# A change to a kernel

A Trainium2 kernel in raw Bass. Each change is traced through the code before it is run; then its result is given, and at the end why.

## The inputs

From the reference program:

~~~python
D_MODEL = 1024
BATCH = 1
SEQ = 512
DEPTH = 1
CTX_LEN = 256
GRID_W = 64
N_MOD = 6
POOL_WINDOWS = (2, 4, 8, 16)
N_POOL_GROUPS = len(POOL_WINDOWS)
POOL_GROUP_DIM = D_MODEL // 8
D_POOL = N_POOL_GROUPS * POOL_GROUP_DIM
HEAD_DIM = 64
N_HEADS = D_MODEL // HEAD_DIM
D_RWKV = N_HEADS * HEAD_DIM
N_DIR = 2
LORA_W = 64
LORA_A = 64
LORA_G = 128
SHORT_CONV = 3
D_CONV = 3 * D_RWKV + N_DIR * LORA_W + N_DIR * LORA_A + LORA_G
N_BRANCHES = 2
D_IN = D_POOL + D_CONV + N_BRANCHES * D_MODEL
GN_EPS = 64e-5
RMS_EPS = 1e-6
DECAY_OFFSET = 0.5
N_GROUPS = 4
EXPERTS_PER_GROUP = 8
N_EXPERTS = N_GROUPS * EXPERTS_PER_GROUP
TOP_K = 2
D_EXPERT = D_MODEL // 4
kernel_name = 'hybrid_pool_rwkv7_hmoe_dit'
_drawn_inputs = setup_inputs
def setup_inputs(seed: int = 0) -> dict:
    key = jax.random.key(seed)
    ks = iter(jax.random.split(key, 40))
    L = DEPTH
    def nrm(shape, scale):
        return jax.random.normal(next(ks), shape, jnp.float32) * scale
    conv_base = jnp.array([0.25, 0.5, 0.25], jnp.float32)[None, :, None]
    return {
        'x': nrm((BATCH, SEQ, D_MODEL), 1.0),
        'c': nrm((BATCH, D_MODEL), 1.0),
        'ctx': nrm((BATCH, CTX_LEN, D_MODEL), 1.0),
        'c_ctx': nrm((D_MODEL,), 1.0),
        'ada_w': nrm((L, D_MODEL, N_MOD * D_MODEL), 0.5 * D_MODEL ** -0.5),
        'ada_b': nrm((L, N_MOD * D_MODEL), 0.02),
        'norm_gains': 1.0 + nrm((L, 4, D_MODEL), 0.05),
        'w_in': nrm((L, D_MODEL, D_IN), D_MODEL ** -0.5),
        'conv_w': conv_base + nrm((L, SHORT_CONV, D_CONV), 0.05),
        'pool_w': nrm((L, N_POOL_GROUPS, POOL_GROUP_DIM, POOL_GROUP_DIM), POOL_GROUP_DIM ** -0.5),
        'pool_scale': 1.0 + nrm((L, D_POOL), 0.05),
        'pool_proj': nrm((L, D_POOL, D_MODEL), D_POOL ** -0.5),
        'w0': jax.random.uniform(next(ks), (L, N_DIR, D_RWKV), jnp.float32, -6.0, 0.0),
        'w2': nrm((L, N_DIR, LORA_W, D_RWKV), 0.1),
        'a0': nrm((L, N_DIR, D_RWKV), 0.5),
        'a2': nrm((L, N_DIR, LORA_A, D_RWKV), 0.1),
        'g2': nrm((L, LORA_G, D_RWKV), LORA_G ** -0.5),
        'k_k': 0.85 + nrm((L, D_RWKV), 0.05),
        'k_a': 1.0 + nrm((L, D_RWKV), 0.05),
        'r_k': nrm((L, N_HEADS, HEAD_DIM), 0.1),
        'lnx_w': 1.0 + nrm((L, D_RWKV), 0.05),
        'lnx_b': nrm((L, D_RWKV), 0.02),
        'rwkv_proj': nrm((L, D_RWKV, D_MODEL), D_RWKV ** -0.5),
        'w_out': nrm((L, D_MODEL, D_MODEL), D_MODEL ** -0.5),
        'router_group_w': nrm((L, D_MODEL, N_GROUPS), D_MODEL ** -0.5),
        'router_group_b': nrm((L, N_GROUPS), 0.01),
        'router_expert_w': nrm((L, D_MODEL, N_EXPERTS), D_MODEL ** -0.5),
        'router_expert_b': nrm((L, N_EXPERTS), 0.01),
        'expert_w_gate': nrm((L, N_EXPERTS, D_MODEL, D_EXPERT), D_MODEL ** -0.5),
        'expert_w_up': nrm((L, N_EXPERTS, D_MODEL, D_EXPERT), D_MODEL ** -0.5),
        'expert_w_down': nrm((L, N_EXPERTS, D_EXPERT, D_MODEL), D_EXPERT ** -0.5),
    }
def setup_inputs(seed=0):
    import zlib
    import numpy as np
    out = dict(_drawn_inputs(seed))
    spreads = {}
    factors = {'lnx_b': 3.52}
    for name, (base, spread) in spreads.items():
        noise = np.random.default_rng([zlib.crc32(name.encode()), seed]).standard_normal(out[name].shape)
        drawn = base * np.exp(spread * noise) if base else spread * noise
        out[name] = __import__('jax').numpy.asarray(drawn.astype(out[name].dtype))
    for name, factor in factors.items():
        out[name] = (out[name] * factor).astype(out[name].dtype)
    return out
~~~

## The kernel

This version passes the check below. Parts that the changes do not touch are left out, as marked.

~~~python
from contextlib import ExitStack
import concourse.bass as bass
import numpy as np
from concourse import mybir
F32 = mybir.dt.float32
U32 = mybir.dt.uint32
I32 = mybir.dt.int32
ALU = mybir.AluOpType
ACT = mybir.ActivationFunctionType
AX = mybir.AxisListType
ds = bass.ds
P = 128
D = 1024
KT = D // P
SEQ, CTX = 512, 256
# ... lines 16 to 20 left out
GRID_W = 64
WINDOWS = (2, 4, 8, 16)
NG, EPG, NE = 4, 8, 32
# ... lines 24 to 46 left out
def pool_table():
    rows = SEQ // GRID_W
# ... lines 49 to 58 left out
def flat(ap, at, n):
    names = "abcdefg"[:len(ap.shape)]
    return ap.rearrange(f"{' '.join(names)} -> ({' '.join(names)})")[ds(at, n)]
class Order:
    def __init__(self, sem, names):
        self.sem, self.names = sem, names
        self.at = {n: k + 1 + len(names) for k, n in enumerate(names)}
# ... lines 66 to 72 left out
    def value(self, name, i=0, back=0):
        return i * len(self.names) + (self.at[name] - back * len(self.names))
def begin(nc, g, I, lr_w, lr_loaded):
    NT, NF, H = TOK // P, 2 * D // 512, 32
    with ExitStack() as ctx:
        sb = lambda n, s, d=F32: ctx.enter_context(nc.sbuf_tensor(n, s, d))
        sem = lambda n: ctx.enter_context(nc.semaphore(n))
        xs, st = g["space"].rearrange("p (t n) -> p t n", n=D), sb("x_stat", [P, 4, NT])
        spare = g["bonus"][:, :, :].rearrange("p k t -> p (k t)")
        xn, sq = spare[:, 0:2 * D].rearrange("p (u n) -> p u n", u=2), spare[:, 2 * D:3 * D]
        rows = spare[:, 3 * D:4 * D].rearrange("p (q n) -> p q n", q=NF // 2)
# ... lines 84 to 88 left out
        pt = ctx.enter_context(nc.psum_tensor("mod_pt", [P, 2, 4, P], F32))
        x_loaded, w_loaded = [sem(f"x_loaded{t}") for t in range(NT)], [sem(f"ada_first{n}") for n in range(NF)]
        c_loaded, small = sem("c_loaded"), sem("small")
        sig_s, lhs_s, summed, meaned, root_s, normed, turned, raw_s = (sem(f"bg_{n}") for n in ("sig", "lhs", "summed", "meaned", "root", "normed", "turned", "raw"))
        mod_s, rows_s, cols_s, ready = sem("bg_mod"), sem("bg_rows"), sem("bg_cols"), sem("bg_ready")
        hT, mod = g["hT"], g["mod"]
        with nc.Block() as block:
            @block.sync
            def _(sp):
                sp.dma_start(cvec[:, :, :], I["cvecs"]).then_inc(c_loaded, 16)
                for t in range(NT):
                    src = I["ctx"][t * P:t * P + P, :] if t < CTX // P else I["x"][(t - 2) * P:(t - 1) * P, :]
                    sp.dma_start(xs[:, t, :], src).then_inc(x_loaded[t], 16)
                sp.dma_start(g["masks"][:, :, :], I["masks"]).then_inc(small, 16)
                sp.dma_start(g["chan"][:, :], I["chan"]).then_inc(small, 16)
                sp.dma_start(bias[:, :], I["ada_b"][:, 0:2 * D]).then_inc(small, 16)
                for n in range(NF):
                    sp.dma_start(w[:, n, :, :], I["ada_w"][n]).then_inc(w_loaded[n], 16)
                sp.dma_start(lr_w[:, :, :, :], I["w_lr"]).then_inc(lr_loaded, 16)
# ... lines 108 to 129 left out
            def _(dve):
# ... lines 131 to 147 left out
                for q in range(NF // 2):
                    dve.wait_ge(cols_s, q + 1)
                    for h in range(2):
                        for v in range(2):
                            at = 2 * H * h + H * v
# ... lines 153 to 187 left out
def low_rank_inputs(nc, g, I, w, wl, first_loads):
    with ExitStack() as ctx:
        sb = lambda n, s, d=F32: ctx.enter_context(nc.sbuf_tensor(n, s, d))
        sem = lambda n: ctx.enter_context(nc.semaphore(n))
# ... lines 192 to 197 left out
            def _(sp):
                first_loads(sp)
            @block.tensor
            def _(pe):
                pe.wait_ge(wl, 16)
                for j in range(3):
                    for part, (a, n) in enumerate(((CTX, SEQ), (0, CTX))):
                        if j == 2 and part == 1:
                            continue
                        for k in range(KT):
                            last = pe.matmul(ps[j][part][:, 0:n], w[:, j, k, :], hT[:, k, a:a + n], start=(k == 0), stop=(k == KT - 1))
                    last.then_inc(mm, 1)
            @block.vector
            def _(dve):
                for j in range(3):
                    dve.wait_ge(mm, j + 1)
                    tap = lambda q: chan[:, 16 + 3 * j + q:17 + 3 * j + q]
                    for part, (a, n) in enumerate(((CTX, SEQ), (0, CTX))):
                        if j == 2 and part == 1:
                            continue
                        s = ps[j][part]
                        dve.tensor_scalar(y[:, j, a:a + n], s[:, 0:n], tap(1), None, ALU.mult)
                        dve.drain()
                        dve.scalar_tensor_tensor(out=y[:, j, a + 1:a + n], in0=s[:, 0:n - 1], scalar=tap(0), in1=y[:, j, a + 1:a + n], op0=ALU.mult, op1=ALU.add)
                        dve.drain()
                        dve.scalar_tensor_tensor(out=y[:, j, a:a + n - 1], in0=s[:, 1:n], scalar=tap(2), in1=y[:, j, a:a + n - 1], op0=ALU.mult, op1=ALU.add)
                        dve.drain()
                    dve.drain().then_inc(cv, 1)
                dve.tensor_copy(xa[:, :], y[:, 1, :])
            @block.scalar
            def _(act):
                act.wait_ge(cv, 1)
                act.activation(xw[:, :], y[:, 0, :], ACT.Tanh)
                act.wait_ge(cv, 3)
                act.activation(xg[:, :], y[:, 2, CTX:TOK], ACT.Sigmoid)
def prepare_buffers(nc, ctx):
    sb = lambda n, s: ctx.enter_context(nc.sbuf_tensor(n, s, F32))
    return sb("pr_w", [P, 2, PREPW]), sb("pr_par", [P, 2, NPAR]), [ctx.enter_context(nc.semaphore(f"pr_wl{u}")) for u in range(2)]
def prepare(nc, g, I, w, par, wload):
    with ExitStack() as ctx:
        sb = lambda n, s, d=F32: ctx.enter_context(nc.sbuf_tensor(n, s, d))
        sem = lambda n: ctx.enter_context(nc.semaphore(n))
# ... lines 240 to 262 left out
        stored = [sem("pr_st0"), sem("pr_st1")]
# ... lines 264 to 273 left out
        def body(u):
            return w[:, u, :].rearrange("p (j n) -> p j n", n=P), lambda q: par[:, u, q:q + 1]
        with nc.Block() as block:
            @block.sync
            def _(sp):
# ... lines 279 to 281 left out
                def store(m, mt):
                    sp.wait_ge(dve_s, dve_o.value("conv_v", m))
                    sp.dma_start(g["v_dram"].rearrange("c p m t -> p c (m t)")[:, :, ds(mt, C)],
                                 v[:, :].rearrange("p (c t) -> p c t", t=C)).then_inc(vstored, 16)
# ... lines 286 to 411 left out
            def _(pool):
                pool_o.start(pool)
                with pool.Fori(0, KT // 2) as i:
                    for u in range(2):
                        m = i * 2 + u
                        rate = rates[:, u, :, :]
                        pool.wait_ge(dve_s, dve_o.value("kraw", m))
                        for d in range(2):
                            pool.wait_ge(act_s, act_o.value(f"sig_a{d}", m))
                            pool.tensor_tensor(kd[:, d, :], rate[:, d, :], k_ka[:, :], ALU.mult)
                            pool.drain()
                            pool_o.done(f"kd{d}", pool.tensor_tensor(kd[:, d, :], kd[:, d, :], k_rest[:, :], ALU.add))
# ... lines 424 to 512 left out
def recurrence(nc, g):
    Q = KT // 2
    OWN = (slice(0, HD), slice(HD, P))
# ... lines 516 to 540 left out
    with ExitStack() as ctx:
        sem = lambda nm: ctx.enter_context(nc.semaphore(nm))
        sb = lambda nm, s: ctx.enter_context(nc.sbuf_tensor(f"rc_{nm}", [P, 2] + s, F32))
# ... lines 544 to 560 left out
        def slot(stage, i, d):
            return bank[:, unit_at[(stage, i, d)] % 4, :, :]
        with nc.Block() as block:
            @block.sync
            def _(sp):
                NY = P * KT * C
# ... lines 567 to 573 left out
                def store(i):
                    sp.wait_ge(dve_s, dve_at[("Y", i, 0)])
                    at = (chunk_of(0, i) - CTX_CHUNKS) * NY
                    sp.dma_start(g["y_chunks"][0:1, at:at + NY].rearrange("a (p n) -> (a p) n", p=P),
                                 yc[i % 2][:, :, :, :].rearrange("p q s t -> p (q s t)")).then_inc(y_stored[i % 2], 16)
# ... lines 579 to 597 left out
            def _(pe):
# ... lines 599 to 611 left out
                def operands(i, part):
# ... lines 613 to 615 left out
                    for j in range(Q):
                        p = part % 2 * Q + j
                        for b in range(2):
                            at = OWN[b]
# ... lines 620 to 627 left out
                def state_products(i, d):
                    u, w = i % 2, 2 * C if i >= CTX_CHUNKS else C
                    out = begin("P", i, d)
                    to = lambda q, s, b: out[OWN[b], q // 2, (q % 2 * 2 + s) * P:(q % 2 * 2 + s) * P + w]
# ... lines 632 to 642 left out
                def across(stage, i, d, lhs, rhs, there):
                    out = begin(stage, i, d)
                    for q in range(Q):
                        for s in range(2):
                            for b in range(2):
                                at, to, k = (OWN[s], OWN[b], s) if there else (OWN[b], OWN[s], b)
# ... lines 649 to 754 left out
            def _(act):
                act.wait_ge(g["u_made"], SEQ // P)
                act.activation(g["u"][:, SEQ // P - 1, :], bank[:, 3, 0, :], ACT.Copy).then_inc(g["u_read"], 1)
                for s, i, d in UNITS:
# ... lines 759 to 763 left out
                    if s == "Z":
                        w, at = 2 * C if i >= CTX_CHUNKS else C, d % 2 * Q
# ... lines 766 to 813 left out
            def _(dve):
# ... lines 815 to 818 left out
                for s, i, d in by_dve:
# ... lines 820 to 824 left out
                    if s == "T1":
# ... lines 826 to 828 left out
                        for side in range(2):
                            at = OWN[side]
# ... lines 831 to 855 left out
def pool_buffers(nc, ctx):
    sb = lambda n, s: ctx.enter_context(nc.sbuf_tensor(n, s, F32))
    space = sb("pl_w_box", [P, KT * D])
    return {"space": space, "pw": sb("pl_pw", [P, 4, P]), "box": space[:, :].rearrange("p (j t n) -> p j t n", j=4, n=SEQ),
            "w_out": space[:, :].rearrange("p (k n) -> p k n", k=KT), "pw_loaded": ctx.enter_context(nc.semaphore("pl_pw_loaded")),
            "boxed": [ctx.enter_context(nc.semaphore(f"pl_box{j}")) for j in range(4)]}
def read_out(nc, g, I, ry, py, merged, pb, later, next_loads):
    with ExitStack() as ctx:
        sb = lambda n, s, d=F32: ctx.enter_context(nc.sbuf_tensor(n, s, d))
        sem = lambda n: ctx.enter_context(nc.semaphore(n))
        NT = SEQ // P
# ... lines 867 to 879 left out
        gate, gated = sem("ro_gates"), sem("ro_gated")
        chan = g["chan"]
        N = 2 * KT
        with nc.Block() as block:
            @block.sync
            def _(sp):
                box = lambda j: sp.dma_start(pb["box"][:, j, :, :], I["pool_box"][j]).then_inc(pb["boxed"][j], 16)
                box(0)
                sp.dma_start(y0[:, :, :, :].rearrange("p c k t -> p c (k t)"),
                             g["y_chunks"][0:1, :].rearrange("a (c p n) -> (a p) c n", c=LAT_CHUNKS, p=P)).then_inc(y_loaded, 16)
                sp.dma_start(pb["pw"][:, :, :], I["pool_w"]).then_inc(pb["pw_loaded"], 16)
                sp.dma_start(g2[:, :], I["g2"]).then_inc(loaded, 16)
                for j in range(1, 4):
                    box(j)
                next_loads(sp)
            @block.tensor
            def _(pe):
# ... lines 897 to 910 left out
                for j in range(N + 5):
# ... lines 912 to 925 left out
                    if j >= 6 and j % 2 == 0:
# ... lines 927 to 931 left out
                        pe.matmul(gates[:, :], g2[:, k * P:k * P + P], g["xg"][:, :], start=True, stop=True).then_inc(gate, 1)
            @block.scalar
            def _(act):
                def read_pool(n):
                    j = n // 2
                    act.wait_ge(pool_made, n + 1)
                    if n % 2 == 0:
                        act.activation(diff[:, j, :], pooled[:, :], ACT.Copy).then_inc(pool_read, 1)
                    else:
                        act.activation(py[:, j, :], pooled[:, :], ACT.Copy, scale=chan[:, 41 + j:42 + j]).then_inc(pool_read, 1)
                read_pool(0)
                for j in range(N + 2):
# ... lines 944 to 948 left out
                    if j >= 2:
                        t = j - 2
                        if t % 2 == 1:
# ... lines 952 to 958 left out
                            act.activation(two, two, ACT.Exp, scale=-0.5).then_inc(rs_s, 2)
# ... lines 960 to 962 left out
            def _(dve):
                dve.tensor_scalar(b2[:, :], chan[:, 33:41], 2.0, None, ALU.mult)
                for j in range(N + 5):
# ... lines 966 to 968 left out
                    if j >= 5:
# ... lines 970 to 973 left out
                        if t % 2 == 1:
# ... lines 975 to 983 left out
                            dve.wait_ge(gate, k + 1)
                            dve.tensor_tensor(out, out, gates[:, :], ALU.mult).then_inc(gated, 1)
MG = 2 * KT + 4 + KT
def merge_buffers(nc, ctx):
    return ctx.enter_context(nc.sbuf_tensor("mg_w", [P, 2, MG, P], F32)), [ctx.enter_context(nc.semaphore(f"mg_loaded{u}")) for u in range(2)]
def merge(nc, g, I, py, ry, merged, w, loaded, next_loads):
    NR, HK = 4 * D // 512, KT // 2
    with ExitStack() as ctx:
        sb = lambda n, s, d=F32: ctx.enter_context(nc.sbuf_tensor(n, s, d))
        sem = lambda n: ctx.enter_context(nc.semaphore(n))
        sig = sb("mg_sig", [P, 2, 2, SEQ])
        acc, brow = sb("mg_acc", [P, 2, 512]), sb("mg_brow", [1, 2, 512])
# ... lines 996 to 1002 left out
        with nc.Block() as block:
# ... lines 1004 to 1026 left out
            def _(pe):
                def rest(n, bank):
                    pe.wait_ge(half_read, 2 * n + 2)
                    pe.matmul(bank[0:32, :], g["mask"]("ones")[:, 0:32], acc[:, n % 2, :], start=True, stop=True).then_inc(row_s, 1)
                for m in range(KT):
# ... lines 1032 to 1037 left out
                    for j, (name, w0, n, src) in enumerate((("gp", 0, KT, None), ("gr", KT, KT, None), ("pp", 2 * KT, 4, py), ("rp", 2 * KT + 4, KT, ry))):
# ... lines 1039 to 1042 left out
                            rhs = hT[:, k, CTX:TOK] if src is None else src[:, k, :]
                            last = pe.matmul(ps[u][j][:, :], w[:, u, w0 + k, :], rhs, start=(k == 0), stop=(k == n - 1))
# ... lines 1045 to 1054 stand in the diff
                    u = m % 2
                    if m >= 2:
                        act.wait_ge(merged_s, m - 1)
                    for k, name in enumerate(("gp", "gr")):
                        act.wait_ge(made[name], m + 1)
                        act.activation(sig[:, u, k, :], ps[u][k][:, :], ACT.Sigmoid).then_inc(opened, 1)
# ... lines 1061 to 1090 left out
def project_out(nc, g, I, merged, x1, logits, w, w_loaded, ew, wl):
    NT = SEQ // P
    with ExitStack() as ctx:
        sb = lambda n, s, d=F32: ctx.enter_context(nc.sbuf_tensor(n, s, d))
        sem = lambda n: ctx.enter_context(nc.semaphore(n))
        spare = g["bonus"][:, :, :].rearrange("p k t -> p (k t)")
        rows, sq = spare[:, 0:3 * D].rearrange("p (a n) -> p a n", a=3), spare[:, 3 * D:4 * D]
# ... lines 1098 to 1103 left out
        pt = ctx.enter_context(nc.psum_tensor("po_pt", [P, KT, P], F32))
# ... lines 1105 to 1110 left out
        with nc.Block() as block:
            @block.sync
            def _(sp):
                sp.dma_start(rw[:, :, :], I["router_w"]).then_inc(loaded, 16)
                sp.dma_start(rb[:, :], I["router_b"]).then_inc(loaded, 16)
                sp.dma_start(rows[:, :, :].rearrange("p a n -> p (a n)"), g["mod_rows"][:, 0:3 * D].to_broadcast([P, 3 * D])).then_inc(loaded, 16)
                for j in range(2):
                    sp.dma_start(gains[:, j, :], I["gains"][j:j + 1, :].to_broadcast([P, D])).then_inc(loaded, 16)
                for t in range(NT):
                    sp.dma_start(x1[:, t, :], I["x"][t * P:t * P + P, :]).then_inc(xload, 16)
                for u in range(EARLY):
                    load_expert(sp, I, ew[u], wl[u], u * P * EXPERT_W)
                for t in range(NT):
                    sp.wait_ge(dve_x, t + 1)
                    sp.dma_start(g["x1_dram"][t * P:t * P + P, :], x1[:, t, :]).then_inc(x1st, 16)
                    sp.wait_ge(dve_f, t + 1)
                    sp.dma_start(g["f_dram"][t * P:t * P + P, :], f[:, t % 2, :]).then_inc(fst[t % 2], 16)
                for u in range(2):
                    sp.wait_ge(fst[u], NT // 2 * 16)
                sp.wait_ge(x1st, NT * 16)
# ... lines 1131 to 1161 left out
            def _(act):
                for t in range(NT):
                    act.wait_ge(pe_m, t + 1)
                    act.activation(sq[:, :], ps[t % 2][:, :], ACT.Square, accum_out=st[:, t, 0:1])
                    act.drain().then_inc(act_sum, 1)
                    act.wait_ge(dve_mean, 2 * t + 1)
                    act.activation(st[:, t, 2:3], st[:, t, 1:2], ACT.Sqrt).then_inc(act_root, 1)
                    act.wait_ge(dve_x, t + 1)
                    act.activation(sq[:, :], x1[:, t, :], ACT.Square, accum_out=st[:, t, 4:5])
                    act.drain().then_inc(act_sum, 1)
                    act.wait_ge(dve_mean, 2 * t + 2)
                    act.activation(st[:, t, 6:7], st[:, t, 5:6], ACT.Sqrt).then_inc(act_root, 1)
                    act.wait_ge(pe_t, t + 1)
                    if t >= 2:
                        act.wait_ge(pe_l, t - 1)
                    act.activation(fT[:, t % 2, :, :], pt[:, :, :], ACT.Copy).then_inc(act_fT, 1)
            @block.vector
            def _(dve):
# ... lines 1180 to 1184 left out
                for t in range(NT):
# ... lines 1186 to 1204 left out
                    dve.tensor_tensor(ft, ft, rows[:, 1, :], ALU.add).then_inc(dve_f, 1)
                dve.wait_ge(pe_l, NT)
                dve.tensor_copy(logits[:, :, :], pl[:, :, 0:36])
PAIRS = NE // 2
FIXED, BIG, ROW_BLOCK = 6, 96, 32
HALF = (NE - FIXED) // 2
SPILL = 16
# ... lines 1212 to 1219 stand in the diff
        sb = lambda n, s, d=F32: ctx.enter_context(nc.sbuf_tensor(n, s, d))
        sem = lambda n: ctx.enter_context(nc.semaphore(n))
# ... lines 1222 to 1227 left out
        span = lambda j, n=1: late[:, j * NT * NE:(j + n) * NT * NE]
        by_token = lambda x: x.rearrange("p (t e) -> p t e", e=NE)
# ... lines 1230 to 1232 left out
        rev, warm = sb("rt_rev", [P, 8]), sb("rt_warm", [P, 1])
        base, cap, over, above, incl, ones, cnt, away = (sb(f"rt_c{j}", [P, NE]) for j in range(8))
# ... lines 1235 to 1251 stand in the diff
        with nc.Block() as block:
            @block.sync
            def _(sp):
                for u in range(EARLY, FIXED):
                    load_expert(sp, I, ew[u], wl[u], u * P * EXPERT_W)
            @block.gpsimd
            def _(pool):
# ... lines 1259 to 1265 stand in the diff
                line(spill_n[:, :], [[1, SPILL]], 0)
                line(first_row[:, :], [[P, TILES + 1]], 0)
                line(row_n[:, :], [[1, P]], -P)
                pool.memset(cap[:, 0:FIXED], float(P // 2))
                pool.memset(ones[:, :], 1.0)
# ... lines 1271 to 1277 stand in the diff
                act.activation(eg[:, :, :], tg[:, :, :], ACT.Exp).then_inc(ex_done, 1)
                act.wait_ge(ex, 2)
                act.activation(e2[:, :, :], mb[:, :, :], ACT.Exp).then_inc(ex_done, 1)
                act.activation(warm[:, :], g["small"][:, 1:2], ACT.Sigmoid)
            @block.tensor
            def _(pe):
                pe.wait_ge(both_ready, 1)
                every = lambda x, t0, t1: x[:, t0:t1, :].rearrange("p t e -> p (t e)")
                pe.matmul(every(totals, 0, NT), g["mask"]("ones"), every(both, 0, NT), start=True, stop=True).then_inc(pref, 1)
                pe.matmul(every(ps, 0, NT), g["mask"]("before"), every(both, 0, NT), start=True, stop=False)
                for t in range(1, NT):
                    last = pe.matmul(every(ps, t, NT), g["mask"]("ones"), every(both, 0, NT - t), start=False, stop=(t == NT - 1))
# ... lines 1290 to 1296 stand in the diff
                def tt(o, a, b, op):
# ... lines 1298 to 1335 left out
                gate = lambda j: R["gate"][:, j, :].unsqueeze(2)
# ... lines 1337 to 1374 left out
                red(slot[:, :, :].rearrange("p j t -> p (j t)").unsqueeze(2), place, ALU.add)
                flat_slot = slot[:, :, :].rearrange("p j t -> p (j t)")
                tt(reached, flat_slot.unsqueeze(2).to_broadcast([P, 2 * NT, TILES + 1]), first_row[:, :].unsqueeze(1).to_broadcast([P, 2 * NT, TILES + 1]), ALU.is_ge)
# ... lines 1378 to 1384 stand in the diff
                tt(cmp, rank[:, :].unsqueeze(1).to_broadcast([P, NR, NR]), seq[:, :].unsqueeze(2).to_broadcast([P, NR, NR]), ALU.is_equal)
                tt(cmp, cmp, eid[:, :].unsqueeze(1).to_broadcast([P, NR, NR]), ALU.mult)
# ... lines 1387 to 1394 stand in the diff
                dve.tensor_copy(R["spill_expert"][:, :], ovq[:, :])
                dve.tensor_copy(R["spill_tiles"][:, :], incl[:, NE - 1:NE])
def load_expert(sp, I, place, sem_, at):
    up, dn = place
    n = KT * 2 * FE
    src = flat(I["w_experts"], at, P * EXPERT_W).rearrange("(p n) -> p n", p=P)
    sp.dma_start(up, src[:, 0:n]).then_inc(sem_, 16)
    sp.dma_start(dn, src[:, n:EXPERT_W]).then_inc(sem_, 16)
def experts(nc, g, I, R, ew, wl, xe, small, out):
    NT = SEQ // P
    with ExitStack() as ctx:
        sb = lambda n, s, d=F32: ctx.enter_context(nc.sbuf_tensor(n, s, d))
        sem = lambda n: ctx.enter_context(nc.semaphore(n))
        spare = g["hT"][:, :, :].rearrange("p k t -> p (k t)")
# ... lines 1409 to 1420 stand in the diff
        got, sq = [units[2 * t:2 * t + 2] for t in range(NT)], units[2 * NT]
        x1, acc = (ew[u][0].rearrange("p (t n) -> p t n", t=NT) for u in (6, 1))
        gt, gain = (ew[6][1][:, q * D:(q + 1) * D] for q in range(2))
        y_spill = got[0][0]
# ... lines 1425 to 1439 left out
        def copy_xT(act, v):
# ... lines 1441 to 1456 stand in the diff
            for k in range(KT):
# ... lines 1458 to 1464 left out
        o = {n: sem(f"sp_{n}") for n in ("idx",) + steps}
        spilled = sem("sp_spilled")
        loaded, gathered, stored = sem("sp_w"), sem("sp_gathered"), sem("sp_stored")
        def spill(eng, body):
            count = eng.value_load(R["spill_tiles"][0:1, 0:1], min_val=0, max_val=SPILL)
            with eng.Fori(0, SPILL) as i:
# ... lines 1471 to 1477 stand in the diff
                for n in range(FIXED, NE):
                    r = n // 2 - FIXED // 2
                    rank = NE - FIXED - 1 - r if n % 2 else r
                    if n >= WSLOTS:
                        sp.wait_ge(s["down"], (n - WSLOTS) // 2 + 1)
                    else:
                        for v in range(2):
                            sp.wait_ge(g["gathered"][v], 16)
                    e = sp.value_load(R["order"][0:1, rank:rank + 1], min_val=0, max_val=NE - 1)
                    load_expert(sp, I, ew[n % WSLOTS], wl[n % WSLOTS], sp.snap(e * NWE))
                sp.wait_ge(s["down"], PAIRS - 2)
# ... lines 1489 to 1509 stand in the diff
                sp.wait_ge(combined, NT * 16)
            @block.gpsimd
# ... lines 1512 to 1522 stand in the diff
                    keep(p)
                pool.sem_inc(o["turned"], 1)
                def body(i):
                    tile = pool.snap(i + PAIRS)
# ... lines 1527 to 1546 stand in the diff
                    pe.wait_ge(g["gathered"][p % 2], (p // 2 + 1) * 16)
                    turn(pe, p % 2).then_inc(s["turned"], 1)
# ... lines 1549 to 1588 left out
                def body(i):
                    pe.wait_ge(gathered, (i + 1) * 16)
# ... lines 1591 to 1597 left out
                    pe.wait_ge(s["y"], PAIRS)
# ... lines 1599 to 1601 left out
            def _(act):
# ... lines 1603 to 1607 left out
                    sigmoid(act, p % 2).then_inc(s["sig"], 1)
                def rows(p):
# ... lines 1610 to 1616 stand in the diff
                    xt(p + 1)
                    if p < FIXED // 2:
                        rows(p)
                for p in range(FIXED // 2, PAIRS):
                    if p + 1 < PAIRS:
# ... lines 1622 to 1624 left out
                    if p + 1 == PAIRS:
                        act.activation(st[:, 0, 3:4], g["small"][:, 1:2], ACT.Sqrt)
                    rows(p)
                def body(i):
                    act.wait_ge(o["turned"], i + 2)
                    copy_xT(act, 0).then_inc(o["xT"], 1)
# ... lines 1631 to 1650 stand in the diff
                def make_h(p):
                    dve.wait_ge(s["sig"], p + 1)
                    hidden(dve, p % 2).then_inc(s["h"], 1)
                make_h(0)
                for p in range(PAIRS):
# ... lines 1656 to 1659 left out
                def body(i):
# ... lines 1661 to 1663 left out
                    copy_hT(dve, 0).then_inc(o["hT"], 1)
                spill(dve, body)
# ... lines 1666 to 1674 stand in the diff
                        add(t + 1)
                    dve.wait_ge(root_s, t + 1)
                    dve.reciprocal(st[:, t, 2:3], st[:, t, 1:2])
                    dve.drain()
                    dve.scalar_tensor_tensor(out=acc[:, t, :], in0=acc[:, t, :], scalar=st[:, t, 2:3], in1=gt, op0=ALU.mult, op1=ALU.mult)
                    dve.drain()
                    dve.tensor_tensor(acc[:, t, :], acc[:, t, :], x1[:, t, :], ALU.add).then_inc(out_s, 1)
# ... lines 1682 to 1725 left out
def program(nc, I, out):
    with ExitStack() as ctx:
        sb = lambda n, s, d=F32: ctx.enter_context(nc.sbuf_tensor(n, s, d))
        dram = lambda n, s, d=F32: nc.dram_tensor(n, s, d, kind="Internal").ap()
# ... lines 1730 to 1732 left out
        g["noted"] = {e: ctx.enter_context(nc.semaphore(f"noted_{e}")) for e in ("pool", "sp")}
# ... lines 1734 to 1746 left out
        g["wp_loaded"], g["u_made"], g["u_read"] = (ctx.enter_context(nc.semaphore(n)) for n in ("wp_loaded", "u_made", "u_read"))
# ... lines 1748 to 1751 left out
        g["gn_eps"] = g["small"][:, 0:1]
        mean_w = sb("mean_w", [P, P])
# ... lines 1754 to 1761 stand in the diff
            pr_w, pr_par, pr_loaded = prepare_buffers(nc, inner)
            def load_prepare(sp):
# ... lines 1764 to 1766 left out
            with ExitStack() as low:
                lr_w, lr_loaded = low.enter_context(nc.sbuf_tensor("lr_w", [P, 3, KT, P], F32)), low.enter_context(nc.semaphore("lr_loaded"))
# ... lines 1769 to 1773 left out
        with ExitStack() as mixers:
            msb = lambda n, s, d=F32: mixers.enter_context(nc.sbuf_tensor(n, s, d))
# ... lines 1776 to 1783 left out
            w_out, w_out_loaded = pb["w_out"], mixers.enter_context(nc.semaphore("w_out_loaded"))
# ... lines 1785 to 1788 left out
            line = lambda t: t[:, :, :].rearrange("p a b -> p (a b)")
            NU, ND = KT * 2 * FE, 2 * D
            spare, left = w_merge[:, :, :, :].rearrange("p u m n -> p (u m n)"), pb["space"][:, :]
            ew = [(line(ry), line(py)), (spare[:, 0:NU], spare[:, NU:NU + ND]), (g["space"][:, 0:NU], g["space"][:, NU:NU + ND])]
            wl = [mixers.enter_context(nc.semaphore(f"ex_w{u}")) for u in range(WSLOTS)]
            project_out(nc, g, I, merged, x1, logits, w_out, w_out_loaded, ew, wl)
            top = msb("ex_top", [P, NU + ND])
# ... lines 1796 to 1802 stand in the diff
            xe = line(g["hT"])[:, 0:2 * D].rearrange("p (v n) -> p v n", v=2)
            route(nc, g, I, logits, R, ew, wl, xe)
            experts(nc, g, I, R, ew, wl, xe, small, out)
# ... lines 1806 to 1815 left out
~~~

## The check

Each version is built for the chip and then run in the instruction-level simulator with its race detector on. The run must end, and the outputs must be finite and agree with the reference within bounds. A version can fail by a data race, a semaphore race, a deadlock, NaN or inf, wrong values, a read of memory that it has not written, or a refusal by the build. The simulator fills memory that was never written with NaN and refuses most reads of bytes that still belong to an earlier tile.

## Change 1, to the kernel above

~~~diff
--- before.py
+++ after.py
@@ -1045,10 +1045,6 @@
                         last.then_inc(made[name], 1)
                 pe.wait_ge(merged_s, KT - 1)
                 rest(KT - 1, ps[0][0])
-            @block.gpsimd
-            def _(pool):
-                for at in range(PAIRS * P, TILES * P, SEQ):
-                    pool.dma_start(g["y_dram"][at:at + SEQ, :], I["x"]).then_inc(g["y_set"], 16)
             @block.scalar
             def _(act):
                 for m in range(KT):
@@ -1212,8 +1208,13 @@
 TILES = PAIRS + SPILL
 WSLOTS, EARLY = 7, 3
 EXPERT_W = KT * 2 * FE + 2 * D
+NO_TOKEN = 4096
 def gather_tokens(pool, g, rows, list_):
-    return pool.indirect_dma_start(out=rows, out_offset=None, in_=g["f_dram"], in_offset=bass.IndirectOffsetOnAxis(ap=list_, axis=0))
+    return pool.indirect_dma_start(out=rows, out_offset=None, in_=g["f_dram"], in_offset=bass.IndirectOffsetOnAxis(ap=list_, axis=0),
+                                   bounds_check=SEQ - 1, oob_is_err=False)
+def scatter_rows(pool, g, rows, list_):
+    return pool.indirect_dma_start(out=g["y_dram"], out_offset=bass.IndirectOffsetOnAxis(ap=list_, axis=0), in_=rows, in_offset=None,
+                                   bounds_check=2 * SEQ - 1, oob_is_err=False)
 def route(nc, g, I, logits, R, ew, wl, xe):
     NT, NR = SEQ // P, NE - FIXED
     with ExitStack() as ctx:
@@ -1235,17 +1236,18 @@
         key, rank, down, up, eid, tie, seq = (sb(f"rt_r{j}", [P, NR]) for j in range(7))
         above4 = span(6).rearrange("p (e t) -> p e t", t=NT)
         ovq, spill_n = sb("rt_ovq", [P, SPILL]), sb("rt_spill_n", [P, SPILL])
-        tokid, slot, tile_n, at = sb("rt_tokid", [P, 2, NT]), sb("rt_slot", [P, 2, NT]), sb("rt_tile_n", [P, 2 * NT, 1]), sb("rt_at", [P, 2 * NT])
+        tokid, slot, tile_n, at = sb("rt_tokid", [P, 2, 2 * NT]), sb("rt_slot", [P, 2, NT]), sb("rt_tile_n", [P, 2 * NT, 1]), sb("rt_at", [P, 2 * NT])
         first_row, row_n = span(8)[:, 0:TILES + 1], span(7)
         spare = g["hT"][:, :, :].rearrange("p k t -> p (k t)")
         row_hot = spare[:, 0:2 * NT * P].rearrange("p (q n) -> p q n", n=P)
         reached = spare[:, 1024:1024 + 2 * NT * (TILES + 1)].rearrange("p (q n) -> p q n", n=TILES + 1)
         tile_hot = spare[:, 1536:1536 + 2 * NT * TILES].rearrange("p (q n) -> p q n", n=TILES)
         cmp = spare[:, 2048:2048 + NR * NR].rearrange("p (a b) -> p a b", a=NR)
-        cmp_spill = spare[:, 3072:3072 + SPILL * NE].rearrange("p (a b) -> p a b", a=SPILL)
+        cmp_spill = spare[:, 2048:2048 + SPILL * NE].rearrange("p (a b) -> p a b", a=SPILL)
+        entries = spare[:, 2816:2816 + 2 * NT * 3 * TILES].rearrange("p (q l n) -> p q l n", l=3, n=TILES)
         ps = ctx.enter_context(nc.psum_tensor("rt_ps", [P, NT, NE], F32))
         totals = ctx.enter_context(nc.psum_tensor("rt_totals", [P, NT, NE], F32))
-        pt = ctx.enter_context(nc.psum_tensor("rt_pt", [P, TILES], F32))
+        pt = ctx.enter_context(nc.psum_tensor("rt_pt", [P, 3, TILES], F32))
         ex, ex_done, cst, both_ready, pref = sem("rt_exp_in"), sem("rt_exp"), sem("rt_cst"), sem("rt_both"), sem("rt_prefix")
         hot, listed, tok_s = sem("rt_hot"), sem("rt_listed"), sem("rt_tok")
         X = AX.X
@@ -1259,7 +1261,8 @@
                 line = lambda t, pattern, base_, channel=0: pool.iota(t, pattern, base=base_, channel_multiplier=channel, allow_small_or_imprecise_dtypes=True)
                 line(rev[:, :], [[-1, 8]], 8)
                 line(base[:, 0:FIXED], [[P // 2, FIXED]], 0)
-                line(tokid[:, :, :], [[0, 2], [P, NT]], 0, 1)
+                line(tokid[:, 0, :].rearrange("p (j t) -> p j t", j=2), [[0, 2], [P, NT]], -NO_TOKEN, 1)
+                line(tokid[:, 1, :].rearrange("p (j t) -> p j t", j=2), [[SEQ, 2], [P, NT]], -NO_TOKEN, 1)
                 line(eid[:, :], [[1, NR]], FIXED)
                 line(tie[:, :], [[-1, NR]], NR)
                 line(seq[:, :], [[1, NR]], 0)
@@ -1271,7 +1274,7 @@
                 pool.drain().then_inc(cst, 1)
                 pool.wait_ge(tok_s, 1)
                 for p in range(2):
-                    gather_tokens(pool, g, xe[:, p, :], R["tok"][:, p:p + 1]).then_inc(g["gathered"][p], 16)
+                    gather_tokens(pool, g, xe[:, p, :], R["lists"][:, 0, p:p + 1]).then_inc(g["gathered"][p], 16)
             @block.scalar
             def _(act):
                 act.wait_ge(ex, 1)
@@ -1290,7 +1293,7 @@
                 last.then_inc(pref, 1)
                 pe.wait_ge(hot, 1)
                 for q in range(2 * NT):
-                    last = pe.matmul(pt[:, :], row_hot[:, q, :], tile_hot[:, q, :], start=(q == 0), stop=(q == 2 * NT - 1))
+                    last = pe.matmul(pt[:, :, :].rearrange("p l n -> p (l n)"), row_hot[:, q, :], entries[:, q, :, :].rearrange("p l n -> p (l n)"), start=(q == 0), stop=(q == 2 * NT - 1))
                 last.then_inc(listed, 1)
             @block.vector
             def _(dve):
@@ -1378,7 +1381,8 @@
                 dve.tensor_tensor(tile_hot, reached[:, :, 0:TILES], reached[:, :, 1:TILES + 1], ALU.subtract)
                 red(tile_n[:, :, :], reached, ALU.add)
                 dve.scalar_tensor_tensor(out=at[:, :], in0=tile_n[:, :, :].rearrange("p q a -> p (q a)"), scalar=float(-P), in1=flat_slot, op0=ALU.mult, op1=ALU.add)
-                dve.tensor_tensor(tile_hot, tile_hot, tokid[:, :, :].rearrange("p j t -> p (j t)").unsqueeze(2).to_broadcast([P, 2 * NT, TILES]), ALU.mult)
+                for l, value in enumerate((tokid[:, 0, :], tokid[:, 1, :], R["gate"][:, :, :].rearrange("p j t -> p (j t)"))):
+                    dve.tensor_tensor(entries[:, :, l, :], tile_hot, value.unsqueeze(2).to_broadcast([P, 2 * NT, TILES]), ALU.mult)
                 dve.drain()
                 tt(row_hot, at[:, :].unsqueeze(2).to_broadcast([P, 2 * NT, P]), row_n[:, :].unsqueeze(1).to_broadcast([P, 2 * NT, P]), ALU.is_equal)
                 dve.drain().then_inc(hot, 1)
@@ -1387,8 +1391,8 @@
                 red(key[:, :].unsqueeze(2), cmp, ALU.add)
                 dve.tensor_copy(R["order"][:, :], key[:, :])
                 dve.wait_ge(listed, 1)
-                dve.tensor_copy(R["tok"][:, :], pt[:, :]).then_inc(tok_s, 1)
-                dve.tensor_copy(R["slot"][:, :, :], slot[:, :, :])
+                dve.tensor_scalar(R["lists"][:, :, :], pt[:, 0:2, :], float(NO_TOKEN), None, ALU.add).then_inc(tok_s, 1)
+                dve.tensor_copy(R["row_gate"][:, :], pt[:, 2, :])
                 tt(cmp_spill, incl[:, :].unsqueeze(1).to_broadcast([P, SPILL, NE]), spill_n[:, :].unsqueeze(2).to_broadcast([P, SPILL, NE]), ALU.is_le)
                 red(ovq[:, :].unsqueeze(2), cmp_spill, ALU.add)
                 ts(ovq[:, :], ovq[:, :], float(NE - 1), None, ALU.min)
@@ -1409,12 +1413,12 @@
         xT = spare[:, 2 * D:4 * D].rearrange("p (v k n) -> p v k n", v=2, k=KT)
         y, sg, h = (small[n].rearrange("p (v n) -> p v n", v=2) for n in ("y", "sig", "h"))
         hT = small["hT"].rearrange("p (v k n) -> p v k n", v=2, k=2)
-        idx = sb("ex_idx", [P, 1, 1], U32)
+        idx, idx_gate = sb("ex_idx", [P, 2, 1], U32), sb("ex_idx_gate", [P, 1])
         p_x = ctx.enter_context(nc.psum_tensor("ex_px", [P, KT, P], F32))
         p_gu = [ctx.enter_context(nc.psum_tensor(f"ex_pgu{u}", [P, 2 * FE], F32)) for u in range(2)]
         p_h = [ctx.enter_context(nc.psum_tensor(f"ex_ph{u}", [P, 2, P], F32)) for u in range(2)]
         p_y = ctx.enter_context(nc.psum_tensor("ex_py", [P, D], F32))
-        NWE, NYE = P * EXPERT_W, P * D
+        NWE = P * EXPERT_W
         up = lambda u: ew[u][0].rearrange("p (k n) -> p k n", k=KT)
         dn = lambda u: ew[u][1].rearrange("p (k n) -> p k n", k=2)
         units = [part[:, q * D:(q + 1) * D] for u in (4, 5) for part in ew[u] for q in range(part.shape[1] // D)]
@@ -1441,16 +1445,14 @@
             return act.activation(xT[:, v, :, :], p_x[:, :, :], ACT.Copy)
         def sigmoid(act, v):
             return act.activation(sg[:, v, :], p_gu[v][:, 0:FE], ACT.Sigmoid)
-        def copy_y(act, to):
-            return act.activation(to, p_y[:, :], ACT.Copy)
+        def copy_y(act, to, gate):
+            return act.activation(to, p_y[:, :], ACT.Copy, scale=gate)
         def hidden(dve, v):
             dve.tensor_tensor(sg[:, v, :], sg[:, v, :], p_gu[v][:, 0:FE], ALU.mult)
             dve.drain()
             return dve.tensor_tensor(h[:, v, :], sg[:, v, :], p_gu[v][:, FE:2 * FE], ALU.mult)
         def copy_hT(dve, v):
             return dve.tensor_copy(hT[:, v, :, :], p_h[v][:, :, :])
-        def store(eng, rows, at, sem_):
-            eng.dma_start(flat(g["y_dram"], at, NYE).rearrange("(p n) -> p n", p=P), rows).then_inc(sem_, 16)
         s = {n: sem(f"ex_{n}") for n in steps}
         yst = [sem(f"ex_y{v}_stored") for v in range(2)]
         def gate_up_one(pe):
@@ -1471,7 +1473,7 @@
                 with eng.If(count > i):
                     body(i)
         vec_loaded, gath, combined = sem("cb_loaded"), [sem(f"cb_g{t}") for t in range(NT)], sem("cb_stored")
-        scaled_s, acc_s, root_s, out_s = (sem(f"cb_{n}") for n in ("scaled", "acc", "root", "out"))
+        acc_s, root_s, out_s = (sem(f"cb_{n}") for n in ("acc", "root", "out"))
         with nc.Block() as block:
             @block.sync
             def _(sp):
@@ -1489,21 +1491,21 @@
                 sp.dma_start(gt, g["mod_rows"][:, 3 * D:4 * D].to_broadcast([P, D])).then_inc(vec_loaded, 16)
                 sp.dma_start(gain, I["gains"][2:3, :].to_broadcast([P, D])).then_inc(vec_loaded, 16)
                 sp.dma_start(x1, g["x1_dram"].rearrange("(t p) n -> p t n", p=P)).then_inc(vec_loaded, 16)
-                sp.wait_ge(g["y_set"], SPILL * P // SEQ * 16)
                 sp.sem_inc(o["down"], 1)
                 def body(i):
                     sp.wait_ge(s["down"], PAIRS)
                     e = sp.value_load(R["spill_expert"][0:1, ds(i, 1)], min_val=0, max_val=NE - 1)
                     at = sp.snap(e * NWE)
-                    at_y = sp.snap(i * NYE + PAIRS * NYE)
                     sp.wait_ge(o["down"], i + 1)
                     load_expert(sp, I, ew[0], loaded, at)
-                    sp.wait_ge(o["y"], i + 1)
-                    store(sp, y_spill, at_y, stored)
-                    sp.wait_ge(stored, i * 16 + 16)
                     sp.sem_inc(g["noted"]["sp"], 1)
                 spill(sp, body)
-                sp.sem_inc(spilled, 1)
+                for v in range(2):
+                    sp.wait_ge(yst[v], PAIRS // 2 * 16)
+                sp.wait_ge(spilled, 1)
+                for t in range(NT):
+                    for j in range(2):
+                        sp.dma_start(got[t][j], g["y_dram"][j * SEQ + t * P:j * SEQ + t * P + P, :]).then_inc(gath[t], 16)
                 for t in range(NT):
                     sp.wait_ge(out_s, t + 1)
                     sp.dma_start(out[0, t * P:t * P + P, :], acc[:, t, :]).then_inc(combined, 16)
@@ -1512,11 +1514,11 @@
             def _(pool):
                 def fetch(p):
                     pool.wait_ge(s["turned"], p - 1)
-                    gather_tokens(pool, g, xe[:, p % 2, :], R["tok"][:, p:p + 1]).then_inc(g["gathered"][p % 2], 16)
+                    gather_tokens(pool, g, xe[:, p % 2, :], R["lists"][:, 0, p:p + 1]).then_inc(g["gathered"][p % 2], 16)
                 fetch(2)
                 def keep(p):
                     pool.wait_ge(s["y"], p + 1)
-                    store(pool, y[:, p % 2, :], p * NYE, yst[p % 2])
+                    scatter_rows(pool, g, y[:, p % 2, :], R["lists"][:, 1, p:p + 1]).then_inc(yst[p % 2], 16)
                 for p in range(PAIRS - 2):
                     if p + 3 < PAIRS:
                         fetch(p + 3)
@@ -1527,20 +1529,21 @@
                     pool.wait_ge(s["turned"], PAIRS)
                     pool.wait_ge(o["turned"], i + 1)
                     pool.sem_inc(g["noted"]["pool"], 1)
-                    pool.tensor_copy(idx[:, 0, :], R["tok"][:, ds(tile, 1)]).then_inc(o["idx"], 1)
+                    pool.tensor_copy(idx_gate[:, :], R["row_gate"][:, ds(tile, 1)])
+                    pool.tensor_copy(idx[:, :, :], R["lists"][:, :, ds(tile, 1)])
+                    pool.drain().then_inc(o["idx"], 1)
                     pool.wait_ge(o["idx"], i + 1)
                     pool.sem_inc(g["noted"]["pool"], 1)
                     gather_tokens(pool, g, xe[:, 0, :], idx[:, 0, 0:1]).then_inc(gathered, 16)
-                spill(pool, body)
+                    pool.wait_ge(o["y"], i + 1)
+                    pool.sem_inc(g["noted"]["pool"], 1)
+                    scatter_rows(pool, g, y_spill, idx[:, 1, 0:1]).then_inc(stored, 16)
+                    pool.wait_ge(stored, i * 16 + 16)
+                    pool.sem_inc(g["noted"]["pool"], 1)
                 keep(PAIRS - 2)
                 keep(PAIRS - 1)
-                for v in range(2):
-                    pool.wait_ge(yst[v], PAIRS // 2 * 16)
-                pool.wait_ge(spilled, 1)
-                for t in range(NT):
-                    for j in range(2):
-                        pool.indirect_dma_start(out=got[t][j], out_offset=None, in_=g["y_dram"],
-                                                in_offset=bass.IndirectOffsetOnAxis(ap=R["slot"][:, j, t:t + 1], axis=0)).then_inc(gath[t], 16)
+                spill(pool, body)
+                pool.sem_inc(spilled, 1)
             @block.tensor
             def _(pe):
                 def turn_tokens(p):
@@ -1610,7 +1613,7 @@
                     act.wait_ge(s["down"], p + 1)
                     if p >= 2:
                         act.wait_ge(yst[p % 2], p // 2 * 16)
-                    copy_y(act, y[:, p % 2, :]).then_inc(s["y"], 1)
+                    copy_y(act, y[:, p % 2, :], R["row_gate"][:, p:p + 1]).then_inc(s["y"], 1)
                 xt(0)
                 for p in range(FIXED // 2 + 1):
                     sig(p)
@@ -1631,20 +1634,14 @@
                     act.wait_ge(o["gu"], i + 1)
                     sigmoid(act, 0).then_inc(o["sig"], 1)
                     act.wait_ge(o["down"], i + 2)
-                    copy_y(act, y_spill).then_inc(o["y"], 1)
+                    copy_y(act, y_spill, idx_gate[:, 0:1]).then_inc(o["y"], 1)
                 spill(act, body)
-                def scale(t):
-                    act.wait_ge(gath[t], 32)
-                    act.activation(got[t][0], got[t][0], ACT.Copy, scale=R["gate"][:, 0, t:t + 1]).then_inc(scaled_s, 1)
                 def root(t):
                     act.wait_ge(acc_s, t + 1)
                     act.activation(sq, acc[:, t, :], ACT.Square, accum_out=st[:, t, 0:1])
                     act.drain()
                     act.activation(st[:, t, 1:2], st[:, t, 0:1], ACT.Sqrt, scale=1.0 / D, bias=g["small"][:, 1:2]).then_inc(root_s, 1)
-                scale(0)
                 for t in range(NT):
-                    if t + 1 < NT:
-                        scale(t + 1)
                     root(t)
             @block.vector
             def _(dve):
@@ -1666,9 +1663,8 @@
                 dve.wait_ge(vec_loaded, 48)
                 dve.tensor_tensor(gt, gt, gain, ALU.mult)
                 def add(t):
-                    dve.wait_ge(scaled_s, t + 1)
                     dve.wait_ge(gath[t], 32)
-                    dve.scalar_tensor_tensor(out=acc[:, t, :], in0=got[t][1], scalar=R["gate"][:, 1, t:t + 1], in1=got[t][0], op0=ALU.mult, op1=ALU.add).then_inc(acc_s, 1)
+                    dve.tensor_tensor(acc[:, t, :], got[t][0], got[t][1], ALU.add).then_inc(acc_s, 1)
                 add(0)
                 for t in range(NT):
                     if t + 1 < NT:
@@ -1754,8 +1750,7 @@
         g["mean_w"] = mean_w[:, :]
         g["f_dram"] = dram("f_rows", [SEQ, D])
         g["x1_dram"] = dram("x1_rows", [SEQ, D])
-        g["y_dram"] = dram("y_rows", [TILES * P, D])
-        g["y_set"] = ctx.enter_context(nc.semaphore("y_set"))
+        g["y_dram"] = dram("y_rows", [2 * SEQ, D])
         with ExitStack() as inner:
             g["xw"] = inner.enter_context(nc.sbuf_tensor("xw_sb", [P, TOK], F32))
             g["xa"] = inner.enter_context(nc.sbuf_tensor("xa_sb", [P, TOK], F32))
@@ -1796,7 +1791,7 @@
             ew += [(left[:, 0:NU], left[:, NU:NU + ND]), (line(g["bonus"]), line(g["hT"])[:, SEQ * KT:]), (top[:, 0:NU], top[:, NU:NU + ND])]
             ew += [(line(merged), line(g["masks"])[:, len(LATE_MASKS) * P:])]
             small = {"y": left[:, NU + ND:], "sig": spare[:, NU + ND:NU + ND + 2 * FE], "h": spare[:, NU + ND + 2 * FE:], "hT": line(pb["pw"])}
-            R = {"slot": msb("slot", [P, 2, SEQ // P], U32), "gate": msb("gate", [P, 2, SEQ // P]), "tok": msb("tok", [P, TILES], U32),
+            R = {"gate": msb("gate", [P, 2, SEQ // P]), "lists": msb("lists", [P, 2, TILES], U32), "row_gate": msb("row_gate", [P, TILES]),
                  "order": msb("order", [P, NE - FIXED], I32),
                  "spill_expert": msb("spill_expert", [P, SPILL], I32), "spill_tiles": msb("spill_tiles", [P, 1], I32)}
             g["gathered"] = [mixers.enter_context(nc.semaphore(f"ex_gathered{v}")) for v in range(2)]
~~~

### Trace

1. Hunks in order.
- merge: the gpsimd prefill of `y_dram` rows 2048 to 4095, signalled by `y_set`, goes.
- Helpers: `NO_TOKEN`, bounds on gathers, new `scatter_rows`.
- route: `tokid` becomes [P,2,8]; `cmp_spill` moves to column 2048; new `entries`; `pt` becomes [P,3,32]; two iotas; the gathers read `R["lists"]`; the matmul has N=96; three products; `lists` and `row_gate` are written.
- experts: `idx` becomes [P,2,1], new `idx_gate`; `copy_y` takes a gate; `store` and `scaled_s` go; sp loses the spill stores and gains eight plain loads of `got`; pool scatters and its `spill` moves behind the last keeps; ACT loses `scale`; DVE `add` is a plain sum.
- program: `y_dram` is [1024, D]; `R` is renamed.

2. Scratch in `hT`, which is 8 x 768 = 6144 columns. TILES = 16 + 16 = 32 and NR = 26. `row_hot` is 0 to 1024, `reached` 1024 to 1288, `tile_hot` 1536 to 1792, `cmp` 2048 to 2724, `cmp_spill` 2048 to 2560, and `entries` 2816 to 2816 + 8·3·32 = 3584. Slot 4's loaded part starts at SEQ*KT = 4096, so the DMA into it stays clear. `xe` is 0 to 2048, clear of `entries` and `cmp`.
Does `cmp_spill` destroy a live `cmp`? `red(key..., cmp, ...)` is the last reader and is issued earlier on the same DVE, with `dve.wait_ge(listed, 1)` and two more instructions between them. The reuse is a write after a read on one engine, and `red` itself ends in `dve.drain()`, so it holds.

3. List values. `tokid[:,0]` is -4096 + 128t + p and `tokid[:,1]` is -4096 + 512j + 128t + p. The flattened order is q = 4j + t, as in `flat_slot`. `tile_hot` is 1 only in the entry's tile; `row_hot` compares slot - 128(tile+1) with -128 + row. The matmul therefore puts row on the partition and (list, tile) on the columns. A filled row sums one nonzero term, for example -3585, and adding 4096 gives 511. An empty row sums zeros and gives 4096. All are integers below 2^24, exact in fp32, and the u32 conversion receives non-negative values.

4. Is `R["gate"]` written before `entries` reads it? The `gate = lambda j` accessor precedes the slot code, and the remaining left-out block (1337 to 1374) ends before `red(slot...)`. Every printed line after that contains no write to it, so the values must come from that block or earlier; the precise write is unseen. Several reduce operations lie between it and the read.
The three products write separate `l` planes, then come `dve.drain()`, the row_hot write, and `dve.drain().then_inc(hot, 1)`; PE waits on `hot`. `pt` is 96 fp32, 384 bytes, inside one 2 KiB bank, with one start at q=0 and one stop at q=7. One PSUM operand for DVE is legal.

5. Can the first gathers overwrite live scratch? They wait for `tok_s`, raised by the `lists` write, itself after `listed`, raised by the last matmul. `row_hot` has been read by then, and DVE's reads of `reached` and `tile_hot` came before the drain. Later DVE work is at 2048 and up.

6. Skipped rows: what does `xe` hold where the index is 4096 > 511? For v=0, all 1024 columns are `row_hot`, 0 or 1. For v=1, columns hold `reached`, `tile_hot` or the `x1` that `project_out` left. Later tiles see earlier token rows. These are finite, so sigmoid and products stay finite; `row_gate` is 0 there, and the scatter index 4096 > 1023 drops the row. Only rows of a matmul's own token are affected, since each token is a separate output partition after the transposes. No NaN route appears.

7. Does every `y_dram` row get written, with the prefill gone? There are 1024 pairs (j, token), each with one slot, one tile and one row, and destination 512j + token. Tiles 0 to 15 go through `keep`; tiles from 16 go through the spill loop up to `spill_tiles`. The destinations cover 0 to 1023 exactly once. The Trainium skill's warning about repeated destination indices in one scatter is not met, because in-bounds indices are unique and the rest are dropped.

8. Main loop on pool. `fetch(3)` waits `turned` >= 2, `keep(0)` waits `y` >= 1; the last trip p=13 skips the fetch and keeps 13; then keep(14), keep(15). ACT for p=2 waits `yst[0]` >= 16, the completion of scatter 0, so each `yst` has one DMA in flight and no mixed partial counts. Final count 8·16 = 128, which sp waits for on both.
Two scatters on opposite semaphores can overlap, but write different rows. Whether the detector takes actual rows or the whole tensor is not printed; the rows themselves do not overlap.

9. Spill, i=0: pool waits `turned` >= 16 and `o["turned"]` >= 1, set by its own increment. It copies `idx_gate` and `idx`, drains, raises `o["idx"]` to 1 and waits for it. That satisfies the skill's warning that consecutive Pool instructions do not order the Q7 cores. It gathers, PE waits `gathered` 16, ACT waits `o["turned"]` 2, then the chain reaches `o["y"]` = 1; pool scatters and waits `stored` 16. i=1: `idx` and `idx_gate` are rewritten only after `o["y"]` 1 and `stored` 16, so ACT's scale read and the DMA's index read are over. A last i=15 waits `stored` 256, consistently.
Does ACT's next `y_spill` write race scatter i? It needs gather i+1, issued after `stored`. It is ordered through `gathered` and `turned`.

10. sp in spill: waits `o["down"]` i+1, then loads `ew[0]`; its own initial increment covers i=0, PE's down product covers later ones. The removed `o["y"]` wait protected only the store. Deadlock question: sp waits `spilled`, which pool raises after its loop; pool's loop needs sp's weight loads, issued in sp's loop before that wait. The moved keeps need only `s["y"]` and precede nothing that feeds `s["y"]`. No cycle.

11. Combine: sp waits both `yst` at 128 and `spilled`, then loads `got[t][j]` from rows 512j + 128t. `spilled` comes after the last `stored` wait, so all writes have landed. `got` occupies slots 4 and 5; all 16 pairs have been scattered, hence their down products are done, and `y_spill` = `got[0][0]` was read out. `gath[t]` reaches 32 and DVE waits for exactly that. Pre-scaling in `copy_y` followed by a sum equals the old weighted sum. ACT `root` still waits `acc_s`.

12. Removed names: printed uses of `y_set`, `scaled_s`, `store`, `NYE`, `R["tok"]` and `R["slot"]` are all replaced. Persistent SBUF growth is 224 bytes per partition plus a few words in block scopes; the total cannot be formed. GpSimd operands are all SBUF; `idx_gate` and `row_gate` are both fp32, and `idx` and `lists` both U32.

13. Weighing: no certain fault was found. The riskiest new access is the plain read of `y_dram` after scattered writes, closed by `sp.wait_ge(yst[v], PAIRS // 2 * 16)` and `sp.wait_ge(spilled, 1)`. The remaining doubt is how overlapping scatters into one DRAM tensor are judged. The forecast is a pass.

Verdict before the run: it passes the check (chance of passing: 77 in 100).

### Result

The version passed the check.

## Why change 1 passed

A near version failed with a data race:

~~~text
RaceCondition: Single-core race (core 0)
READ(rt_at) without proper synchronization with prior op WRITE(rt_at) which is DVE instruction #904, but this READ is only synchronized with DVE instructions through #903.
Prior Instruction I-12721 : DVE TensorScalarPtr out=[dt.float32@rt_at_set:[[8, 128], [1, 8]]] in=[dt.float32@rt_tile_n_set:[[8, 128], [1, 8]], -128, dt.float32@rt_slot_set:[[8, 128], [1, 8]]] op0=AluOpType.mult reverse0=False op1=AluOpType.add reverse1=False apply_transpose=False is_tensor_scalar_addr=False is_scalar_tensor_tensor=True is_tensor_tensor_scan=False negate_second_output=False 
[cut]
~~~

From that version to this one:

~~~diff
--- before.py
+++ after.py
@@ -1384,4 +1384,5 @@
                 for l, value in enumerate((tokid[:, 0, :], tokid[:, 1, :], R["gate"][:, :, :].rearrange("p j t -> p (j t)"))):
                     dve.tensor_tensor(entries[:, :, l, :], tile_hot, value.unsqueeze(2).to_broadcast([P, 2 * NT, TILES]), ALU.mult)
+                dve.drain()
                 tt(row_hot, at[:, :].unsqueeze(2).to_broadcast([P, 2 * NT, P]), row_n[:, :].unsqueeze(1).to_broadcast([P, 2 * NT, P]), ALU.is_equal)
                 dve.drain().then_inc(hot, 1)
~~~

The easiest place to break is the hand-over of `at` on the vector engine. It is written by `dve.scalar_tensor_tensor(out=at[:, :], ...)`, and the three `entries` products follow. Then `tt(row_hot, at[:, :]...)` reads it. The line that keeps this right is the plain `dve.drain()` between the products and that read. The starting kernel had the same drain, after the single in-place `tile_hot` product.

The near version lacks only that line. Its message names the write of `rt_at`, DVE instruction #904, with a TensorScalarPtr whose operands match that line, and a read synchronized only through #903. The reading instruction is cut off, but the `row_hot` comparison is the likely reader, since it reads `at` right after the point where the drain is absent.

The rule, from the message, is that queue order on the vector engine does not synchronize a read with an earlier write. The Trainium skill's VectorE page agrees that its pipeline flush does not make a same-engine read-after-write safe. It also measured one intervening DVE instruction removing the stale read, and here three intervene, yet the checker still reports the pair. What the near version would do on a chip is not run.

The later `dve.drain().then_inc(hot, 1)` comes after the read, so it cannot replace the missing drain.

The trace in hindsight. The forecast was right. No single step decided it; steps 7 to 11 closed the DRAM coverage, spill and combine orders. Step 4 listed the deciding `dve.drain()` but tied it to the three products and never to `at`, so the easiest break went unexamined.

Step 2 is false in "two more instructions between them": the copy to `R["order"]`, the `tensor_scalar` into `lists` and the copy to `row_gate` make three besides the wait. The order still holds.

Step 4 left the write of `R["gate"]` to lines not printed, and step 10 did so for the PE's `o["down"]` increment. The pass settles step 8's doubt about overlapping scatters for this checker only.

To carry over. When a chain of vector instructions is rewritten around a drain, list every buffer written before that drain and read after it, including small ones the edit does not name, such as `at` here.
